# A change to a kernel

A Trainium2 kernel in raw Bass. Each change is traced through the code before it is run; then its result is given, and at the end why.

## The inputs

From the reference program:

~~~python
D_MODEL = 1024
BATCH = 1
SEQ = 512
DEPTH = 2
GRID_W = 64
CTX_LEN = 256
HEAD_DIM = 64
ATTN_HEADS = 8
KV_HEADS = 2
Q_PER_KV = ATTN_HEADS // KV_HEADS
ATTN_WIDTH = ATTN_HEADS * HEAD_DIM
KV_WIDTH = KV_HEADS * HEAD_DIM
WINDOW = 128
BLOCK = 128
FOURIER_GROUPS = 4
FOURIER_GROUP_DIM = 64
FOURIER_WIDTH = FOURIER_GROUPS * FOURIER_GROUP_DIM
CONV_GROUPS = 4
CONV_WIDTH = 256
CONV_TAPS = 3
MIX_WIDTH = ATTN_WIDTH + FOURIER_WIDTH + CONV_WIDTH
PROJ_SIZES = (ATTN_WIDTH, KV_WIDTH, KV_WIDTH, ATTN_WIDTH,
              FOURIER_WIDTH, FOURIER_WIDTH,
              CONV_WIDTH, CONV_WIDTH, CONV_WIDTH, CONV_WIDTH)
PROJ_WIDTH = 2 * ATTN_WIDTH + 2 * KV_WIDTH + 2 * FOURIER_WIDTH + 4 * CONV_WIDTH
ROPE_FREQS = HEAD_DIM // 4
ROPE_BASE = 10000.0
NORM_EPS = 1e-6
A_HEADS = 6
A_PAIRS = ((128, 1), (512, 4), (2048, 16))
B_HEADS = 4
B_QK_DIM = 32
B_V_DIM = 2 * B_QK_DIM
C_HEADS = 6
C_Q_LORA = 256
C_KV_LORA = 128
C_NOPE = 64
C_ROPE = 32
C_V = 64
ROPE_THETA = 10000.0
def setup_inputs(seed=0):
    out = dict(first_inputs(seed))
    for name, value in second_inputs(seed + 1).items():
        if name != "x":
            out[name + "_2"] = value
    return out
def setup_inputs(seed=0):
    import zlib
    import numpy as np
    out = dict(_drawn_inputs(seed))
    spreads = {}
    factors = {'b_mod': 2.918,
     'sink': 8.0,
     'conv_b': 8.0,
     'q_norm_g_2': 8.0,
     'kv_norm_g_2': 8.0,
     'diff_lambda_2': 7.142,
     'subln_g_2': 6.466}
    for name, (base, spread) in spreads.items():
        noise = np.random.default_rng([zlib.crc32(name.encode()), seed]).standard_normal(out[name].shape)
        drawn = base * np.exp(spread * noise) if base else spread * noise
        out[name] = __import__('jax').numpy.asarray(drawn.astype(out[name].dtype))
    for name, factor in factors.items():
        out[name] = (out[name] * factor).astype(out[name].dtype)
    return out
~~~

## The kernel

This version passes the check below. Parts that the changes do not touch are left out, as marked.

~~~python
from contextlib import ExitStack
import numpy as np
import concourse.bass as bass
from concourse import mybir
F32 = mybir.dt.float32
F32R = mybir.dt.float32r
ALU = mybir.AluOpType
ACT = mybir.ActivationFunctionType
AX_X = mybir.AxisListType.X
P = 128
D = 1024
KD = D // P
SEQ, CTX, DEPTH = 512, 256, 2
XT, CT = SEQ // P, CTX // P
TOK = SEQ + CTX
NT = XT + CT
# ... lines 17 to 26 left out
RAW, SPLIT = 3, 2
UP_SLOT = 1
TILE = 2048
PIECE = 512
# ... lines 31 to 35 left out
        self.sem = ctx.enter_context(nc.semaphore(name))
        self.seen = seen.setdefault(name, {})
        self.count = 0
    def nth(self, key, by=1):
        self.count += by
        self.seen[key] = self.count
        return by
    def name_latest(self, key):
        self.seen[key] = self.count
    def at(self, key):
        return self.seen.get(key, 1)
    def after(self, key):
        return self.sem, self.at(key)
def _constants():
# ... lines 50 to 59 left out
    def rotation(n, half):
        r = np.zeros((n, n), f)
        for i in range(n):
            first = (i % (2 * half)) < half
# ... lines 64 to 103 left out
def _program(nc, I, out, seen):
    ctx = ExitStack()
    with ctx:
        base = -(-nc.sbuf_base // 64) * 64
        names = {}
        def at(name, shape, off, dt=F32):
            n = 4 * int(np.prod(shape[1:]))
            assert base + off + n <= nc.sbuf_usable_end, (name, off, n)
            names[name] = (off, n)
            return nc.alloc_sbuf_tensor_at(name, shape, dt, offset=base + off)
# ... lines 114 to 133 left out
        rstd = put("rstd", [P, 16])
# ... lines 135 to 141 left out
        res = put("res", [P, XT, D])
        res_c_at = off
        res_c = put("res_c", [P, CT, D])
# ... lines 145 to 168 left out
        xn = at("xn", [P, NT, D], mix_at)
        first_hi = [at(f"first_hi{i}", [P, TILE], names["h_hi"][0] + 4 * TILE * i, F32R) for i in range(3)]
        first_lo = [at(f"first_lo{i}", [P, TILE], names["h_lo"][0] + 4 * TILE * i, F32R) for i in range(3)]
# ... lines 172 to 264 left out
        s_hi = Signal(nc, ctx, seen, "hi")
# ... lines 266 to 278 left out
        s_lo = Signal(nc, ctx, seen, "lo")
# ... lines 280 to 310 left out
        s_first_lo = Signal(nc, ctx, seen, "first_lo")
# ... lines 312 to 320 left out
        s_tile_hi = Signal(nc, ctx, seen, "tile_hi")
        s_tile_lo = Signal(nc, ctx, seen, "tile_lo")
# ... lines 323 to 330 left out
        s_vectors = Signal(nc, ctx, seen, "vectors")
# ... lines 332 to 336 left out
        s_x_landed = [Signal(nc, ctx, seen, f"x_landed{i}") for i in range(3)]
        s_xn = Signal(nc, ctx, seen, "xn")
# ... lines 339 to 343 left out
        def mod_tile(l, j):
            return ((l, "mod", j), [(lambda r: r.rearrange("p (k c) -> p k c", k=KD),
                                     cols(I["w_mod"][l], 256 * j, 256 * j + 256))], True)
        def mix_tiles(l):
            t = []
            def proj(what, parts):
                t.append(((l, *what), [(lambda r, o=o, n=n: r.rearrange("p (k c) -> p k c", k=KD)[:, :, o:o + n],
                                        cols(I["w_in"][l], a, a + n)) for o, a, n in parts], True))
# ... lines 352 to 358 left out
            for part in ("cos", "sin"):
                t.append(((l, "dft", part), [(lambda r: r.rearrange("p (k c) -> p k c", k=XT),
                                              I[f"dft_{part}{SEQ}"].rearrange("(k p) c -> p k c", p=P))], True))
            if l < DEPTH - 1:
                t.append(((l, "dft", "ctx"), [
                    (lambda r, i=i: r[:, 512 * i:512 * i + 512].rearrange("p (k c) -> p k c", k=CT),
                     I[f"dft_{part}{CTX}"].rearrange("(k p) c -> p k c", p=P))
# ... lines 366 to 373 left out
        def second_tiles(l):
            y = DEPTH + l
            t = []
            for what, *cut in SECOND:
                if what == "up":
                    up = []
                    for k in range(2):
                        w = I["w_uq_2"][l][P * k:P * k + P, :].rearrange("p (h c) -> p h c", h=C_HEADS)
# ... lines 382 to 384 left out
                    w = I["w_ukv_2"][l].rearrange("p (h c) -> p h c", h=C_HEADS)
# ... lines 386 to 389 left out
                elif what in ("c", "av"):
                    j, a, n = cut
                    t.append(((y, what, j), [(lambda r, n=n: r[:, 0:4 * n].rearrange("p (k c) -> p k c", k=4),
                                              I["w_in_2"][l][512 * j:512 * j + 512, a:a + n].rearrange("(k p) c -> p k c", p=P))], True))
                else:
                    j, a, n = cut
                    t.append(((y, what, j), [(lambda r, n=n: r[:, 0:KD * n].rearrange("p (k c) -> p k c", k=KD),
                                              cols(I["w_in_2"][l], a, a + n))], True))
            for ch in range(2):
                w = I["w_o_2"][l][:, 512 * ch:512 * ch + 512].rearrange("(k p) c -> p k c", p=P)
# ... lines 400 to 402 left out
            for j in range(FC):
                t.append(((y, "ff", j), [
                    (lambda r, i=i: r.rearrange("p (k c) -> p k c", k=KD)[:, :, P * i:P * i + P],
                     cols(I[w][l], P * j, P * j + P)) for i, w in enumerate(("w_gate_2", "w_up_2"))], True))
            for j in range(FC // 2):
                t.append(((y, "down", j), [(lambda r: r.rearrange("p (k c) -> p k c", k=2),
                                         I["w_down_2"][l][256 * j:256 * j + 256, :].rearrange("(k p) c -> p k c", p=P))], True))
            return t
        stream = []
        mods_in_attention = {0: [(0, j) for j in range(8, 12)] + [(1, j) for j in range(8)],
                             1: [(1, j) for j in range(8, 12)]}
        FIRST = [(0, "mod", j) for j in (0, 4, 1, 5, 2, 6, 3, 7)]
        for l in range(DEPTH):
            outs = [((l, "out", ch, kh), [square(I["w_out"][l], ch, kh)], True) for ch, kh in ((0, 1), (0, 0), (1, 0), (1, 1))]
# ... lines 417 to 423 stand in the diff
        place = {what: n for n, (what, _, _) in enumerate(stream)}
        splits = [what for what, _, is_split in stream if is_split and what not in FIRST]
        split_at = {what: i for i, what in enumerate(splits)}
        assert all(split_at[(DEPTH + l, "up")] % SPLIT == UP_SLOT for l in range(DEPTH))
        mods_all = FIRST + [what for what, _, _ in stream if what[1] == "mod" and what not in FIRST]
# ... lines 429 to 435 stand in the diff
            return {"c": 4 * 416, "av": 4 * 384}.get(what[1], 2 * CT * CTX if what[1:] == ("dft", "ctx") else TILE)
        landed, counts = [], [0] * RAW
        for n, (_, loads, _) in enumerate(stream):
            counts[n % RAW] += 16 * len(loads)
            landed.append(counts[n % RAW])
        landed_sems = [ctx.enter_context(nc.semaphore(f"tile_landed{r}")) for r in range(RAW)]
        def raw_of(what):
            return raw[:, place[what] % RAW, :]
        def wait_landed(eng, what):
            n = place[what]
            eng.wait_ge(landed_sems[n % RAW], landed[n])
        consts = [(rot[:], I["rot"]),
                  (cos1[:], I["cos1"]), (sin1[:], I["sin1"]),
                  (band_mid[:], I["band_mid"]), (band_first[:], I["band_first"]),
                  (sinks[:], I["sink"].rearrange("l h -> (l h)").partition_broadcast(P)),
                  (table[0:BUCKETS, :], I["rel_bias_2"]), (table[BUCKETS:, :], I["pick"]), (hot[:], I["hot"])]
        vectors = [(ident[:], I["ident"]), (fold[:], I["fold"]),
                   (vec[0:8, :], I["c"].rearrange("a (r p) -> (a r) p", p=P)),
                   (vec[8:16, :], I["c_ctx"].rearrange("(r p) -> r p", p=P))]
        VB = []
        for l in range(DEPTH):
            b0 = 16 + 48 * l
            VB.append(dict(b_mod=b0, g_pre=b0 + 24, g_post=b0 + 32, conv_w=b0 + 40, conv_b=b0 + 46))
            vectors += [(vec[b0:b0 + 24, :], I["b_mod"][l].rearrange("(r p) -> r p", p=P)),
                       (vec[b0 + 24:b0 + 32, :], I["g_pre"][l].rearrange("(r p) -> r p", p=P)),
                       (vec[b0 + 32:b0 + 40, :], I["g_post"][l].rearrange("(r p) -> r p", p=P)),
                       (vec[b0 + 40:b0 + 46, :], I["conv_w"][l].rearrange("t (r p) -> (t r) p", p=P)),
                       (vec[b0 + 46:b0 + 48, :], I["conv_b"][l].rearrange("(r p) -> r p", p=P))]
        LG = 16 + 48 * DEPTH
        vectors += [(vec[LG:LG + 4, :], I["q_norm_g_2"].rearrange("l (r p) -> (l r) p", p=P)), (vec[LG + 4:LG + 6, :], I["kv_norm_g_2"])]
        NV = LG + 6
        def units1(l):
            u = []
            for h in range(HEADS):
                b = HD * (h // 4)
                for i in range(XT + (CT if l < DEPTH - 1 else 0)):
                    vs = [v1[:, XT + j, b:b + HD] for j in range(CT)]
                    keys = [(0, SEQ, CTX)]
                    if i < XT:
                        lo, hi = max(0, i - 1), min(XT - 1, i + 1)
                        vs += [v1[:, j, b:b + HD] for j in range(lo, hi + 1)]
                        keys.append((CTX, P * lo, P * (hi - lo + 1)))
# ... lines 478 to 490 left out
        def units2():
            def unit(kind, h, i, q, k, v, mask, at_col):
                n = P * (i + 1)
                return dict(kind=kind, head=h, i=i, n=n, q=q[:, P * i:P * i + P], k=k[:, 0:n], vs=[v[:, j, HD * h:HD * h + HD] for j in range(i + 1)],
                            mask=mask[:, 384 - P * i:SEQ], col=at_col + HD * h, second=False, first=False)
            pairs, others = [], []
            for h in range(B_HEADS):
                for i in SLOT_ORDER:
                    two = [unit("b", h, i, bq[:, 2 * h + m, :], bk[:, 2 * h + m, :], vb, strip(A_HEADS + h), 384) for m in range(2)]
                    two[0]["first"], two[1]["second"] = True, True
# ... lines 501 to 514 left out
            for i, x in enumerate(u):
                x["rank"] = None
                if not x["first"]:
# ... lines 518 to 560 left out
        MOD_STEP = (4, 6)
        def tx(l, k):
            return k % 4 if l == 0 else k
        def slots(y):
            return sc, pt, 1024, (2, 1, 1, 4)
# ... lines 566 to 579 stand in the diff
                        sp.dma_start(dst, src).then_inc(s_consts.sem, 16)
                    for dst, src in ((dft_ccos[:], I["dft_ccos"]), (dft_csin[:], I["dft_csin"])):
                        sp.dma_start(dst, src).then_inc(s_wf_landed.sem, 16)
                    sp.wait_ge(s_wf_zero.sem, s_wf_zero.at(0))
                    for l in range(DEPTH):
                        for h in range(2):
                            sp.dma_start(wf[HD * h:HD * h + HD, l, :, HD * h:HD * h + HD],
                                         I["w_fourier"][l].rearrange("(c h) a b -> h a c b", h=2)[h]).then_inc(s_wf_landed.sem, 16)
                if what == (0, "bc"):
                    sp.wait_ge(s_bias_row.sem, 16)
                    for h in range(A_HEADS + B_HEADS):
                        sp.dma_start(scratch[h].rearrange("(p n) -> p n", n=SEQ + P),
                                     row[h:h + 1, :].broadcast_to((P, SEQ + P))).then_inc(s_bias_rows.sem, 16)
                if what == (1, "q", 1):
                    sp.wait_ge(s_scores.sem, s_scores.at((0, len(units1(0)) - 1)))
                    for dst, src in ((cos1[:], I["cos1"]), (sin1[:], I["sin1"])):
# ... lines 596 to 601 stand in the diff
            sp.wait_ge(s_stored.sem, 16 * XT)
# ... lines 603 to 615 stand in the diff
                if a % HALF == 0:
                    pool.wait_ge(s_tile_hi.sem, s_tile_hi.at((what, a // HALF)))
                pool.tensor_tensor(w_lo[:, i % SPLIT, a:e], raw_of(what)[:, a:e], w_hi[:, i % SPLIT, a:e].bitcast(F32),
                                   ALU.subtract).then_inc(s_tile_lo.sem, s_tile_lo.nth((what, p)))
                s_tile_lo.name_latest(what)
            def ctx_lo(l, k):
# ... lines 622 to 641 stand in the diff
            pool.memset(wf[:], 0.0).then_inc(s_wf_zero.sem, s_wf_zero.nth(0))
            for i, what in enumerate(splits):
                if i == 0:
                    continue
                if what == (1, "q", 0):
                    for t in range(NT - 1):
                        x_ = res[:, t, :] if t < XT else res_c[:, t - XT, :]
                        pool.wait_ge(s_y_gated.sem, s_y_gated.at((0, t)))
                        pool.tensor_tensor(x_, x_, y1[:, t, :], ALU.add).then_inc(s_x_final.sem, s_x_final.nth((0, t)))
                if what == (1, "kv"):
                    for k in range(KD):
                        ctx_lo(1, k)
                if what[1:] == ("o", 0, 0):
                    R = slice(HD, QC)
                    pool.wait_ge(s_kr_parts.sem, s_kr_parts.at(what[0]))
                    pool.wait_ge(s_tile_lo.sem, s_tile_lo.at(splits[i - 1]))
# ... lines 658 to 662 left out
                for p in range(-(-width(what) // PIECE)):
                    tile_lo_part(i, p)
        @block.scalar
        def _(act):
            todo = list(splits)
            def split_next(halves=(0, 1)):
                if not todo:
                    return
                what = todo[0]
                i = split_at[what]
                for n in halves:
                    if n == 0:
                        if i >= SPLIT:
                            act.wait_ge(s_mm.sem, s_mm.at(("tile", splits[i - SPLIT])))
                        wait_landed(act, what)
                    a, b = HALF * n, min(HALF * n + HALF, width(what))
                    if a < b:
                        act.activation(w_hi[:, i % SPLIT, a:b], raw_of(what)[:, a:b], ACT.Copy).then_inc(s_tile_hi.sem, s_tile_hi.nth((what, n)))
                    if n == 1:
                        s_tile_hi.name_latest(what)
                        todo.pop(0)
            def root(key, a, n):
                act.wait_ge(s_var.sem, s_var.at(key))
                act.activation(rstd[:, a:a + n], ssq[:, a:a + n], ACT.Sqrt).then_inc(s_root.sem, s_root.nth(key))
            def squares(l, t):
                src = res[:, t, :] if t < XT else res_c[:, t - XT, :]
                act.activation(xn[:, t, :], src, ACT.Square, accum_out=ssq[:, 8 + t:9 + t]).then_inc(s_ssq.sem, s_ssq.nth((l, "pre", t)))
# ... lines 690 to 704 left out
            def exp_units(y, units, at_step):
                s_, t_, width, (n_s, n_t, n_o, n_b) = slots(y)
                for step in range(len(units) + n_b - 1):
# ... lines 708 to 716 left out
                    i = step
                    if i < len(units):
                        u = units[i]
                        n = P * len(u["vs"]) + 1
                        act.wait_ge(s_scored.sem, s_scored.at((y, i)))
# ... lines 722 to 728 stand in the diff
            act.wait_ge(s_cond.sem, s_cond.at(0))
            act.activation(cond_hl[:, :, 0:2], cond[:], ACT.Copy).then_inc(s_cond_hi.sem, s_cond_hi.nth(0))
            def first_hi_part(i):
                what = FIRST[i]
                if 3 <= i < 6:
                    act.wait_ge(s_mm.sem, s_mm.at(("tile", FIRST[i - 3])))
                wait_landed(act, what)
                for n in range(2):
                    a = HALF * n
                    act.activation(first_hi[first_slot[i]][:, a:a + HALF], raw_of(what)[:, a:a + HALF],
                                   ACT.Copy).then_inc(s_tile_hi.sem, s_tile_hi.nth((what, n)))
                s_tile_hi.name_latest(what)
            def first_row(i):
                act.wait_ge(s_mm.sem, s_mm.at(("tile", FIRST[i])))
                if i >= 2:
                    act.wait_ge(s_mod.sem, s_mod.at(FIRST[i - 2]))
                act.activation(mod_row[:, i % 2, :], ps[:, ROW_BANK[i], 0:256], ACT.Copy).then_inc(s_mod_row.sem, s_mod_row.nth(FIRST[i]))
# ... lines 746 to 748 left out
            def first_rows(m):
                act.wait_ge(s_nt.sem, s_nt.at((0, 2 * m + 1)))
                for k in (2 * m, 2 * m + 1):
                    act.wait_ge(s_mod_x.sem, s_mod_x.at((0, k)))
                    if k >= 4:
                        act.wait_ge(s_lo_c.sem, s_lo_c.at((0, k - 4)))
                    act.activation(tmp_x[:, tx(0, k), :], ps[:, 3, CTX * (k % 2):CTX * (k % 2) + CTX], ACT.Identity, scale=mod_a[:, 1, k:k + 1],
# ... lines 756 to 785 stand in the diff
                nt, nc_ = (NT, TOK) if both else (XT, SEQ)
                parts = 2 if both else 1
                if l > 0:
                    for k in range(KD):
                        act.wait_ge(s_mod_x.sem, s_mod_x.at((l, k)))
# ... lines 791 to 797 left out
                def fm(what, c, func, dst, scale=1.0, n_parts=parts):
                    nonlocal n_fm
                    for part in range(n_parts):
# ... lines 801 to 804 left out
                        act.activation(dst[:, a:a + n], ps[:, b, 0:n], func, scale=scale).then_inc(s_proj.sem, s_proj.nth((l, what, c, part)))
                    n_fm += 1
                for j in range(2):
                    for c in range(2):
                        fm(("q", j), c, ACT.Copy, q1[:, 2 * j + c, :], scale=-HD ** -0.5)
                    split_next()
# ... lines 811 to 815 left out
                split_next()
# ... lines 817 to 822 left out
                split_next()
# ... lines 824 to 827 left out
                for what, func, dst in (("gf", ACT.Silu, gf), ("zc", ACT.Copy, cz), ("bc", ACT.Copy, cb)):
                    for c in range(2):
                        fm((what,), c, func, dst[:, c, :])
                    split_next()
                n_fm += 2
                split_next()
# ... lines 834 to 836 left out
                split_next()
                act.wait_ge(s_conv_gate.sem, s_conv_gate.at((l, 1)))
                for j in range(2):
                    for c in range(2):
                        fm(("ga", j), c, ACT.Silu, ga[:, 2 * j + c, :])
                    split_next()
# ... lines 843 to 847 left out
                for i in range(2):
# ... lines 849 to 855 left out
                    split_next()
                if both:
# ... lines 858 to 860 left out
                                             ACT.Copy).then_inc(s_four_out.sem, s_four_out.nth((l, i, "ctx")))
                    split_next()
# ... lines 863 to 865 left out
                def between(step):
# ... lines 867 to 872 left out
                    if step < 4:
                        act.wait_ge(s_side.sem, s_side.at((l, step)))
                        src = gf[:, step, 0:nc_] if step < 2 else cb[:, step - 2, 0:nc_]
                        act.activation(h_hi[:, 4 + step, 0:nc_], src, ACT.Copy).then_inc(s_hi.sem, s_hi.nth((l, "s", step)))
                    if step % MOD_STEP[l] == 3 and mods:
                        mod_out_row(mods.pop(0))
                        split_next((0,))
                        halves.append(step)
                    elif halves and step == halves[-1] + 2:
                        halves.pop()
                        split_next((1,))
                exp_units(l, units1(l), between)
                while mods:
                    mod_out_row(mods.pop(0))
                    split_next()
# ... lines 888 to 892 left out
                split_next()
# ... lines 894 to 900 left out
                split_next()
# ... lines 902 to 908 left out
                if both:
                    for st in range(nt + 3):
# ... lines 911 to 917 left out
                        if 0 <= t < NT:
# ... lines 919 to 923 left out
                    split_next()
                    split_next()
                else:
# ... lines 927 to 929 left out
                    split_next()
# ... lines 931 to 935 left out
                    split_next()
                    root((l, "post", 3), 3, 1)
            for l in range(DEPTH):
# ... lines 939 to 969 left out
                for dst, src in ((cos2[:], I["cos2"]), (sin2[:], I["sin2"]),
# ... lines 971 to 973 left out
                    act.dma_start(dst, src).then_inc(s_layer_consts.sem, s_layer_consts.nth(y, 16))
# ... lines 975 to 1000 left out
                act.dma_start(strips_g[:, 0, :], I["causal"]).then_inc(s_causal.sem, s_causal.nth(y, 16))
# ... lines 1002 to 1006 left out
                for what, dst, scale in (("kn", kc, 1.0), ("qn", qc, -QC ** -0.5)):
                    for c in range(3):
                        act.wait_ge(s_mm.sem, s_mm.at((y, what, c)))
                        for g in range(2):
                            act.activation(dst[0:HD, 2 * c + g, :], ps[HD * g:HD * g + HD, CB[what][c], :], ACT.Copy, scale=scale).then_inc(s_proj.sem, s_proj.nth((y, what, c, g)))
# ... lines 1012 to 1016 left out
                for step in range(STEPS):
# ... lines 1018 to 1033 left out
                    if step == 10:
                        split_next((1,))
# ... lines 1036 to 1042 left out
                for i, w in enumerate(("ln1_g_2", "ln1_b_2")):
                    act.dma_start(ln1[:, i, :], I[w][l].partition_broadcast(P)).then_inc(s_ln.sem, s_ln.nth((y, 1), 16))
                for n, k in enumerate(REST):
                    act.wait_ge(s_aot.sem, s_aot.at((y, k)))
                    act.activation(g_hi[:, CHUNKS.index(k), :], ps[:, n % 4, :], ACT.Copy).then_inc(s_hi.sem, s_hi.nth((y, "m", k)))
                    if n == 1:
                        split_next()
                split_next()
                split_next()
                for t in range(2):
                    root((y, 1, t), t, 1)
                split_next()
# ... lines 1055 to 1057 left out
                split_next()
# ... lines 1059 to 1061 left out
                for j in range(FC):
# ... lines 1063 to 1066 left out
                    split_next()
                act.wait_ge(s_lo.sem, s_lo.at((y, "f", FC - 1)))
                act.wait_ge(s_hi.sem, s_hi.at((y, "f", FC - 1)))
                for i, w in enumerate(("ln2_g_2", "ln2_b_2")):
                    act.dma_start(ln2[:, i, :], I[w][l].partition_broadcast(P)).then_inc(s_ln.sem, s_ln.nth((y, 2), 16))
                for j in range(FC // 2 - 2):
                    split_next()
                for t in range(XT):
                    if t == 2 and l + 1 < DEPTH:
                        split_next()
                        for i in range(2):
                            hi_rows(s_xt, y + 1, "t", i)
                    if t == 3 and l + 1 < DEPTH:
                        split_next()
                    root((y, 2, t), t, 1)
        @block.tensor
        def _(pe):
            emptied = {b: (s_vectors.sem, 16 * len(vectors)) for b in range(8)}
# ... lines 1085 to 1088 left out
            def need(what, upto):
                p = -(-upto // PIECE) - 1
                if pieces.get(what, -1) < p:
                    pe.wait_ge(s_tile_lo.sem, s_tile_lo.at((what, p)))
# ... lines 1093 to 1095 left out
            def mm3(o, lhs, rhs, first, last):
                pe.matmul(o, lhs[1], rhs[0], start=first, stop=False)
# ... lines 1098 to 1109 left out
            def turn_rows(turned, ready, before, y, what, t):
                pe.wait_ge(ready.sem, ready.at((before, t)))
                for g in range(2):
# ... lines 1113 to 1115 left out
                    for c in range(4):
                        m = pe.transpose(ps[:, b, P * c:P * c + P], res[:, t, P * (4 * g + c):P * (4 * g + c) + P], ident[:])
# ... lines 1118 to 1186 left out
            pe.wait_ge(s_vectors.sem, 16 * len(vectors))
# ... lines 1188 to 1190 left out
            pe.wait_ge(s_cond_lo.sem, s_cond_lo.at(0))
            pe.wait_ge(*emptied[7])
            pe.wait_ge(s_cond_rep.sem, s_cond_rep.at(0))
            def first_mod(i):
                what, o = FIRST[i], ps[:, ROW_BANK[i], 0:256]
# ... lines 1196 to 1202 stand in the diff
                        m = pe.matmul(o, cond_rep[:, k, :], (lo, hi)[part][:, 256 * k:256 * k + 256], start=part == 0 and k == 0, stop=part == 1 and k == KD - 1)
                m.then_inc(s_mm.sem, s_mm.nth(what))
                left(what)
            def first_turn(i):
                pe.wait_ge(s_mod_row.sem, s_mod_row.at(FIRST[i]))
                for c in range(2):
                    m = pe.matmul(ps[:, ROW_BANK[i], 256 + 2 * c:258 + 2 * c], mod_row[:, i % 2, P * c:P * c + P], fold[:], start=True, stop=True)
                m.then_inc(s_mod.sem, s_mod.nth(FIRST[i]))
            def turn_pair(m):
                for t in range(NT):
                    if m == 0:
                        pe.wait_ge(s_xn.sem, s_xn.at((0, t)))
                for k in (2 * m, 2 * m + 1):
                    pe.wait_ge(*emptied[k % 2])
                    emptied[k % 2] = s_mod_x.after((0, k))
                pe.wait_ge(*emptied[3])
                emptied[3] = s_mod_c.after((0, 2 * m + 1))
                for k in (2 * m, 2 * m + 1):
                    for t in range(NT):
                        o = ps[:, k % 2, P * t:P * t + P] if t < XT else ps[:, 3, CTX * (k % 2) + P * (t - XT):CTX * (k % 2) + P * (t - XT) + P]
                        x = pe.transpose(o, xn[:, t, P * k:P * k + P], ident[:])
                    x.then_inc(s_nt.sem, s_nt.nth((0, k)))
            def first_rows(k):
                what = (0, "q", 0)
                w = both_parts(begin(what), lambda r: r.rearrange("p (k c) -> p k c", k=KD))
                need(what, 256 * (k + 1))
                for part, n, a in ((0, SEQ, 0), (1, CTX, SEQ)):
                    if part == 0:
                        pe.wait_ge(s_lo.sem, s_lo.at((0, "n", k)))
                    else:
                        pe.wait_ge(s_lo_c.sem, s_lo_c.at((0, k)))
                    for c in range(2):
                        b = 4 + 2 * part + c
                        if k == 0:
                            pe.wait_ge(*emptied[b])
                            emptied[b] = s_proj.after((0, ("q", 0), c, part))
                        m = mm3(ps[:, b, 0:n], both_parts(w, lambda r: r[:, k, P * c:P * c + P]),
                                both_parts((h_hi, h_lo), lambda r: r[:, k, a:a + n]), k == 0, k == KD - 1)
                        if k == KD - 1:
# ... lines 1242 to 1266 stand in the diff
                nt, nc_ = (NT, TOK) if both else (XT, SEQ)
                parts = 2 if both else 1
                if l > 0:
                    for k in range(KD):
                        pe.wait_ge(*emptied[k % 4])
# ... lines 1272 to 1274 left out
                        for t in range(NT):
                            if k == 0:
                                pe.wait_ge(s_xn.sem, s_xn.at((l, t)))
                            o = ps[:, k % 4, P * t:P * t + P] if t < XT else ps[:, 4 + k % 2, P * (t - XT):P * (t - XT) + P]
                            m = pe.transpose(o, xn[:, t, P * k:P * k + P], ident[:])
# ... lines 1280 to 1352 left out
                for what in ("gf", "zc", "bc", "cc", "gc"):
                    w = begin((l, what))
                    for c in range(2):
                        if n_rot < 5:
# ... lines 1357 to 1360 left out
                            src = q1[:, i, 0:SEQ] if i < 4 else k1[:, 0:SEQ]
                            pe.matmul(ps[:, b, :], rot[:], src, start=True, stop=True).then_inc(s_rot.sem, s_rot.nth((l, i)))
# ... lines 1363 to 1399 left out
                        pe.wait_ge(s_four_out.sem, s_four_out.at((l, 1, c if part == 0 else "ctx")))
# ... lines 1401 to 1468 left out
            for l in range(DEPTH):
# ... lines 1470 to 1593 left out
                def mix(r):
# ... lines 1595 to 1725 left out
        def _(dve):
# ... lines 1727 to 1730 left out
            def inverse(key, a, n):
                dve.wait_ge(s_root.sem, s_root.at(key))
                step(V.reciprocal(rstd[:, a:a + n], rstd[:, a:a + n]))
            def lo_part(dst, src, hi, key, wait_key):
                dve.wait_ge(s_hi.sem, s_hi.at(wait_key))
                V.tensor_tensor(dst, src, hi.bitcast(F32), ALU.subtract).then_inc(s_lo.sem, s_lo.nth(key))
# ... lines 1737 to 1776 left out
            V.tensor_tensor(cond_hl[:, :, 2:4], cond[:], cond_hl[:, :, 0:2].bitcast(F32), ALU.subtract).then_inc(s_cond_lo.sem, s_cond_lo.nth(0))
# ... lines 1778 to 1796 left out
            def pre_norm(l, t):
                inverse((l, "pre", t), 8 + t, 1)
                src = res[:, t, :] if t < XT else res_c[:, t - XT, :]
                V.tensor_scalar(xn[:, t, :], src, rstd[:, 8 + t:9 + t], None, ALU.mult).then_inc(s_xn.sem, s_xn.nth((l, t)))
            def lo_rows(y, what, t):
                for g in range(2):
                    lo_part(g_lo[:, 4 * g:4 * g + 4, P * t:P * t + P], ps[:, bank_of(y, what, t) + g, :].rearrange("p (c n) -> p c n", c=4),
                            g_hi[:, 4 * g:4 * g + 4, P * t:P * t + P], (y, what, t, g), (y, what, t, g))
# ... lines 1805 to 1812 stand in the diff
                V.tensor_tensor(mod[:, :, 2 * j:2 * j + 2], ps[:, ROW_BANK[i], 256:260].rearrange("p (c s) -> p s c", s=2),
                                vec_t[:, VB[0]["b_mod"] + 2 * j:VB[0]["b_mod"] + 2 * j + 2].unsqueeze(1).broadcast_to((P, 2, 2)),
                                ALU.add).then_inc(s_mod_in.sem, s_mod_in.nth(i))
                if i % 2 == 1:
                    k = 2 * (i // 2)
# ... lines 1818 to 1858 stand in the diff
                nt, nc_ = (NT, TOK) if both else (XT, SEQ)
                parts = 2 if both else 1
                for st in range(KD + 2) if l > 0 else ():
                    k = st
# ... lines 1863 to 1879 left out
                for g in range(nt // 2):
                    dve.wait_ge(s_uf_hi.sem, s_uf_hi.at((l, g)))
                    V.tensor_tensor(uf_lo[:, 2 * g:2 * g + 2, :].rearrange("p t c -> p (t c)"), ps[:, (6, 7, 5)[g], :],
                                          uf_hi[:, 2 * g:2 * g + 2, :].rearrange("p t c -> p (t c)").bitcast(F32), ALU.subtract).then_inc(s_uf_lo.sem, s_uf_lo.nth((l, g)))
# ... lines 1884 to 1915 left out
                for g in range(KVH):
                    own = slice(HD * g, HD * g + HD)
                    for to in (slice(HD - HD * g, P - HD * g), own):
                        V.tensor_tensor(k_lo[g][to, :], k1[own, :], k_twice[own, g, :].bitcast(F32),
                                        ALU.subtract).then_inc(s_k_lo.sem, s_k_lo.nth((l, g)))
                        if g == 0 and to is own:
                            dve.wait_ge(s_k_lo.sem, s_k_lo.at((l, 0)))
                def q_lo(h):
                    b = HD * (h // 4)
                    dve.wait_ge(s_q_hi.sem, s_q_hi.at((l, h)))
                    V.tensor_tensor(q_parts[HD - b:2 * HD - b, h % 2, 0:nc_], q1[b:b + HD, h % 4, 0:nc_],
                                    q_parts[b:b + HD, h % 2, 0:nc_].bitcast(F32), ALU.subtract).then_inc(s_q_lo.sem, s_q_lo.nth((l, h)))
# ... lines 1928 to 1935 left out
                def side_lo(st):
# ... lines 1937 to 1939 left out
                    if 0 <= c < 4:
                        src = gf[:, c, 0:nc_] if c < 2 else cb[:, c - 2, 0:nc_]
                        lo_part(h_lo[:, 4 + c, 0:nc_], src, h_hi[:, 4 + c, 0:nc_], (l, "s", c), (l, "s", c))
# ... lines 1943 to 1965 left out
                def post_norm(t):
                    s = 0 if t < XT else 1
                    x_ = res[:, t, :] if t < XT else res_c[:, t - XT, :]
                    inverse((l, "post", t), t, 1)
                    dve.wait_ge(s_gate_b.sem, s_gate_b.at((l, s)))
                    V.scalar_tensor_tensor(y1[:, t, :], y1[:, t, :], rstd[:, t:t + 1], gate_b[:, s, :],
# ... lines 1972 to 1977 left out
                if both:
                    for st in range(nt + 3):
# ... lines 1980 to 1983 left out
                        if 0 <= st - 2 < NT:
# ... lines 1985 to 1996 left out
            for l in range(DEPTH):
# ... lines 1998 to 2002 left out
                for t in range(XT):
                    b = bank_of(y, "t", t)
                    V.tensor_scalar(c_in[:, t, 0:256], ps[:, b, 0:256], rstd[:, t:t + 1], None, ALU.mult).then_inc(s_latn.sem, s_latn.nth((y, "q", t)))
                    V.tensor_scalar(c_in[:, t, 256:384], ps[:, b, 256:384], rstd[:, 4 + t:5 + t], None, ALU.mult).then_inc(s_latn.sem, s_latn.nth((y, t)))
                V.memset(qa[HD:P, 0::2, :], 0.0).then_inc(s_padded.sem, s_padded.nth(y))
                V.memset(qa[0:HD, 1::2, :], 0.0).then_inc(s_padded.sem, s_padded.nth(y))
                for what, dst, scale in (("bq", bq, -32 ** -0.5), ("bk", bk, 1.0)):
                    for c in range(2):
                        for m in range(4):
                            dve.wait_ge(s_b_hi.sem, s_b_hi.at((y, what, c, m, True)))
                            for other in (1, 3) if what == "bq" else (2, 3):
                                own, to = slice(32 * m, 32 * m + 32), 32 * ((m + other) % 4)
                                hi = dst[own, 4 * c + m, :].bitcast(F32)
                                V.scalar_tensor_tensor(dst[to:to + 32, 4 * c + m, :], ps[own, BB[what][c], :], scale, hi,
                                                       ALU.mult, ALU.subtract).then_inc(s_b_lo.sem, s_b_lo.nth((y, what, c)))
                for i in range(3):
# ... lines 2019 to 2023 left out
                    hi, lo = (cq_hi[:, i, :], cq_lo[:, i, :]) if i < 2 else (ckv_hi[:], ckv_lo[:])
# ... lines 2025 to 2119 left out
                def norm(n, w, done, t):
# ... lines 2121 to 2123 left out
                    V.scalar_tensor_tensor(res[:, t, :], res[:, t, :], rstd[:, t:t + 1], w[:, 1, :], ALU.mult, ALU.add).then_inc(done.sem, done.nth((y, t)))
# ... lines 2125 to 2169 left out
~~~

## The check

Each version is built for the chip and then run in the instruction-level simulator with its race detector on. The run must end, and the outputs must be finite and agree with the reference within bounds. A version can fail by a data race, a semaphore race, a deadlock, NaN or inf, wrong values, a read of memory that it has not written, or a refusal by the build. The simulator fills memory that was never written with NaN and refuses most reads of bytes that still belong to an earlier tile.

## Change 1, to the kernel above

~~~diff
--- before.py
+++ after.py
@@ -417,7 +417,7 @@
             mix = mix_tiles(l)
             if l == 0:
                 first = [mod_tile(0, j) for _, _, j in FIRST]
-                mix = first[:6] + mix[:1] + first[6:] + mix[1:]
+                mix = first + mix
             stream += mix + [mod_tile(*m) for m in mods_in_attention[l]] + outs
         for l in range(DEPTH):
             stream += second_tiles(l)
@@ -429,7 +429,6 @@
         mod_at = {what: i for i, what in enumerate(mods_all)}
         first_slot = (0, 1, 2, 0, 1, 2, 3, 4)
         ROW_BANK = (4, 5, 6, 7, 2, 4, 2, 2)
-        POOL_COLS = 640
         def width(what):
             if what[1] == "up":
                 return 2 * C_HEADS * (QC + HD)
@@ -566,14 +565,14 @@
         block = ctx.enter_context(nc.Block())
         @block.sync
         def _(sp):
-            sp.dma_start(res[:, 0:2, :], I["x"][0, 0:2 * P, :].rearrange("(t p) d -> p t d", p=P)).then_inc(s_x_landed[0].sem, 16)
-            sp.dma_start(res[:, 2:4, :], I["x"][0, 2 * P:4 * P, :].rearrange("(t p) d -> p t d", p=P)).then_inc(s_x_landed[1].sem, 16)
-            sp.dma_start(res_c[:], I["ctx"][0].rearrange("(t p) d -> p t d", p=P)).then_inc(s_x_landed[2].sem, 16)
+            for dst, src in vectors[::2]:
+                sp.dma_start(dst, src).then_inc(s_vectors.sem, 16)
             for n, (what, loads, _) in enumerate(stream):
                 if n >= RAW:
-                    sp.wait_ge(s_tile_lo.sem, s_tile_lo.at(stream[n - RAW][0]))
                     if stream[n - RAW][0] in FIRST:
                         sp.wait_ge(s_first_lo.sem, s_first_lo.at(stream[n - RAW][0]))
+                    else:
+                        sp.wait_ge(s_tile_lo.sem, s_tile_lo.at(stream[n - RAW][0]))
                 if what == (0, "kv"):
                     sp.wait_ge(s_mm.sem, s_mm.at(("tile", FIRST[7])))
                     for dst, src in consts:
@@ -596,6 +595,10 @@
                         sp.dma_start(dst, src).then_inc(s_cos_again.sem, s_cos_again.nth(1, 16))
                 for into, src in loads:
                     sp.dma_start(into(raw[:, n % RAW, :]), src).then_inc(landed_sems[n % RAW], 16)
+                if n == RAW - 1:
+                    sp.dma_start(res[:, 0:2, :], I["x"][0, 0:2 * P, :].rearrange("(t p) d -> p t d", p=P)).then_inc(s_x_landed[0].sem, 16)
+                    sp.dma_start(res[:, 2:4, :], I["x"][0, 2 * P:4 * P, :].rearrange("(t p) d -> p t d", p=P)).then_inc(s_x_landed[1].sem, 16)
+                    sp.dma_start(res_c[:], I["ctx"][0].rearrange("(t p) d -> p t d", p=P)).then_inc(s_x_landed[2].sem, 16)
             for t in range(XT):
                 sp.wait_ge(s_x_final.sem, s_x_final.at((2 * DEPTH - 1, t)))
                 sp.dma_start(out[0, P * t:P * t + P, :], res[:, t, :]).then_inc(s_stored.sem, 16)
@@ -603,13 +606,6 @@
         @block.gpsimd
         def _(pool):
             pool.memset(ones[:], 1.0).then_inc(s_ones.sem, s_ones.nth(0))
-            def first_lo_part(i):
-                what, hi, lo = FIRST[i], first_hi[first_slot[i]], first_lo[first_slot[i]]
-                pool.wait_ge(s_tile_hi.sem, s_tile_hi.at((what, 0)))
-                for a in range(0, POOL_COLS, PIECE):
-                    e = min(POOL_COLS, a + PIECE)
-                    pool.tensor_tensor(lo[:, a:e], raw_of(what)[:, a:e], hi[:, a:e].bitcast(F32),
-                                       ALU.subtract).then_inc(s_tile_lo.sem, s_tile_lo.nth(what))
             def tile_lo_part(i, p):
                 what, a = splits[i], PIECE * p
                 e = min(width(what), a + PIECE)
@@ -622,20 +618,12 @@
                 pool.wait_ge(s_hi_c.sem, s_hi_c.at((l, k)))
                 pool.tensor_tensor(h_lo[:, k, SEQ:], tmp_x[:, tx(l, k), :], h_hi[:, k, SEQ:].bitcast(F32),
                                    ALU.subtract).then_inc(s_lo_c.sem, s_lo_c.nth((l, k)))
-            for i in range(6):
-                first_lo_part(i)
-            tile_lo_part(0, 0)
-            ctx_lo(0, 0)
-            ctx_lo(0, 1)
-            tile_lo_part(0, 1)
-            ctx_lo(0, 2)
-            ctx_lo(0, 3)
-            first_lo_part(6)
-            tile_lo_part(0, 2)
-            first_lo_part(7)
-            ctx_lo(0, 4)
-            ctx_lo(0, 5)
-            tile_lo_part(0, 3)
+            for m in range(3):
+                for k in (2 * m, 2 * m + 1):
+                    ctx_lo(0, k)
+                if m < 2:
+                    tile_lo_part(0, 2 * m)
+                    tile_lo_part(0, 2 * m + 1)
             ctx_lo(0, 6)
             ctx_lo(0, 7)
             pool.wait_ge(s_mm.sem, s_mm.at(("tile", FIRST[7])))
@@ -722,7 +710,7 @@
                         act.activation(s_[:, i % n_b, 0:n], s_[:, i % n_b, 0:n], ACT.Exp, bias=small[:, 0, i % 8:i % 8 + 1], scale=-1.0,
                                        accum_out=small[:, 1, i % 8:i % 8 + 1]).then_inc(s_probs.sem, s_probs.nth((y, i)))
                     at_step(step)
-            for dst, src in vectors:
+            for dst, src in vectors[1::2]:
                 act.dma_start(dst, src).then_inc(s_vectors.sem, 16)
             act.wait_ge(s_vec_t.sem, s_vec_t.at(0))
             act.activation(cond[:], vec_t[:, 0:16].rearrange("p (s k) -> p k s", s=2), ACT.Silu).then_inc(s_cond.sem, s_cond.nth(0))
@@ -756,30 +744,43 @@
                                    bias=mod[:, 1, k:k + 1]).then_inc(s_mod_c.sem, s_mod_c.nth((0, k)))
                     act.wait_ge(s_mm.sem, s_mm.at(("tile", FIRST[3 + (4 * TOK * (k + 1) - 1) // (4 * TILE)])))
                     act.activation(h_hi[:, k, 0:SEQ], tmp_n[:, k % 3, :], ACT.Copy).then_inc(s_hi.sem, s_hi.nth((0, "n", k)))
+            def first_ctx(m):
+                for k in (2 * m, 2 * m + 1):
                     ctx_hi(0, k)
+            first_hi_part(0)
+            first_hi_part(1)
+            first_hi_part(2)
+            first_row(0)
             act.wait_ge(s_x_landed[0].sem, 16)
             squares(0, 0)
             squares(0, 1)
+            first_row(1)
             act.wait_ge(s_x_landed[1].sem, 16)
             squares(0, 2)
+            first_row(2)
             act.wait_ge(s_x_landed[2].sem, 16)
             squares(0, 4)
             root((0, "pre"), 8, NT)
-            for i in range(6):
-                first_hi_part(i)
-                if i >= 2:
-                    first_row(i - 2)
+            first_hi_part(3)
+            first_hi_part(4)
+            first_hi_part(5)
+            first_row(3)
+            first_row(4)
+            first_hi_part(6)
             first_rows(0)
-            split_next()
-            first_row(4)
+            first_hi_part(7)
+            first_ctx(0)
             first_row(5)
+            first_row(6)
+            split_next((0,))
             first_rows(1)
-            first_hi_part(6)
-            first_hi_part(7)
-            first_row(6)
+            first_row(7)
+            first_ctx(1)
+            split_next((1,))
             first_rows(2)
-            first_row(7)
+            first_ctx(2)
             first_rows(3)
+            first_ctx(3)
             split_next()
             for l in range(DEPTH):
                 both = l < DEPTH - 1
@@ -1196,7 +1197,6 @@
                 hi, lo = first_hi[first_slot[i]], first_lo[first_slot[i]]
                 pe.wait_ge(*emptied[ROW_BANK[i]])
                 emptied[ROW_BANK[i]] = s_mod_in.after(i)
-                pe.wait_ge(s_tile_lo.sem, s_tile_lo.at(what))
                 pe.wait_ge(s_first_lo.sem, s_first_lo.at(what))
                 for part in range(2):
                     for k in range(KD):
@@ -1242,25 +1242,28 @@
                             m.then_inc(s_mm.sem, s_mm.nth((0, ("q", 0), c, part)))
                 if k == KD - 1:
                     left(what)
+            first_mod(0)
+            first_mod(1)
+            first_turn(0)
+            first_mod(2)
+            first_turn(1)
+            first_turn(2)
+            first_mod(3)
+            first_mod(4)
+            first_turn(3)
             turn_pair(0)
-            first_mod(0)
-            for i in range(1, 6):
-                first_mod(i)
-                first_turn(i - 1)
+            first_turn(4)
+            first_mod(5)
+            turn_pair(1)
+            first_mod(6)
             first_turn(5)
-            first_rows(0)
-            turn_pair(1)
-            first_rows(1)
-            first_mod(6)
-            first_rows(2)
+            first_mod(7)
             first_turn(6)
             turn_pair(2)
-            first_rows(3)
-            first_mod(7)
-            first_rows(4)
             first_turn(7)
+            first_rows(0)
             turn_pair(3)
-            for k in range(5, KD):
+            for k in range(1, KD):
                 first_rows(k)
             for l in range(DEPTH):
                 both = l < DEPTH - 1
@@ -1805,8 +1808,7 @@
             def first_lo_part(i):
                 what, hi, lo = FIRST[i], first_hi[first_slot[i]], first_lo[first_slot[i]]
                 dve.wait_ge(s_tile_hi.sem, s_tile_hi.at(what))
-                V.tensor_tensor(lo[:, POOL_COLS:], raw_of(what)[:, POOL_COLS:], hi[:, POOL_COLS:].bitcast(F32),
-                                ALU.subtract).then_inc(s_first_lo.sem, s_first_lo.nth(what))
+                V.tensor_tensor(lo[:], raw_of(what), hi[:].bitcast(F32), ALU.subtract).then_inc(s_first_lo.sem, s_first_lo.nth(what))
             def first_in(i):
                 j = FIRST[i][2]
                 dve.wait_ge(s_mod.sem, s_mod.at(FIRST[i]))
@@ -1818,41 +1820,58 @@
                     g = vec_t[:, VB[0]["g_pre"] + k:VB[0]["g_pre"] + k + 2].unsqueeze(1).broadcast_to((P, 2, 2))
                     dve.wait_ge(s_mod_in.sem, s_mod_in.at(i))
                     step(V.scalar_tensor_tensor(mod_a[:, :, k:k + 2], mod[:, :, KD + k:KD + k + 2], 1.0, g, ALU.add, ALU.mult))
-            def first_rows(m):
+            def first_shift(m):
                 for k in (2 * m, 2 * m + 1):
                     dve.wait_ge(s_nt.sem, s_nt.at((0, k)))
                     if k >= 3:
                         dve.wait_ge(s_lo.sem, s_lo.at((0, "n", k - 3)))
                     V.tensor_scalar(tmp_n[:, k % 3, :], ps[:, k % 2, :], mod_a[:, 0, k:k + 1], mod[:, 0, k:k + 1],
                                     ALU.mult, ALU.add).then_inc(s_mod_x.sem, s_mod_x.nth((0, k)))
+            def first_rows(m):
                 for k in (2 * m, 2 * m + 1):
                     dve.wait_ge(s_mod_x.sem, s_mod_x.at((0, k)))
                     lo_part(h_lo[:, k, 0:SEQ], tmp_n[:, k % 3, :], h_hi[:, k, 0:SEQ], (0, "n", k), (0, "n", k))
-            for t, landed_at in ((3, 1), (5, 2)):
+            def first_square(t, landed_at):
                 src = res[:, t, :] if t < XT else res_c[:, t - XT, :]
                 dve.wait_ge(s_x_landed[landed_at].sem, 16)
                 step(V.tensor_tensor_reduce(xn[:, t, :], src, src, 1.0, 0.0, ALU.mult, ALU.add, ssq[:, 8 + t:9 + t]))
+            def first_norm(t):
+                src = res[:, t, :] if t < XT else res_c[:, t - XT, :]
+                dve.wait_ge(s_x_landed[(0, 0, 1, 1, 2, 2)[t]].sem, 16)
+                V.tensor_scalar(xn[:, t, :], src, rstd[:, 8 + t:9 + t], None, ALU.mult).then_inc(s_xn.sem, s_xn.nth((0, t)))
+            first_lo_part(0)
+            first_lo_part(1)
+            first_lo_part(2)
+            first_in(0)
+            first_square(3, 1)
+            first_in(1)
+            first_in(2)
+            first_square(5, 2)
             for t in (0, 1, 2, 4):
                 dve.wait_ge(s_ssq.sem, s_ssq.at((0, "pre", t)))
             V.tensor_scalar(ssq[:, 8:8 + NT], ssq[:, 8:8 + NT], 1.0 / D, EPS, ALU.mult, ALU.add).then_inc(s_var.sem, s_var.nth((0, "pre")))
             inverse((0, "pre"), 8, NT)
-            for t in range(NT):
-                dve.wait_ge(s_x_landed[(0, 0, 1, 1, 2, 2)[t]].sem, 16)
-                src = res[:, t, :] if t < XT else res_c[:, t - XT, :]
-                V.tensor_scalar(xn[:, t, :], src, rstd[:, 8 + t:9 + t], None, ALU.mult).then_inc(s_xn.sem, s_xn.nth((0, t)))
-            for i in range(6):
-                first_lo_part(i)
-                if i >= 2:
-                    first_in(i - 2)
+            for t in range(3):
+                first_norm(t)
+            first_lo_part(3)
+            first_lo_part(4)
+            for t in range(3, NT):
+                first_norm(t)
+            first_lo_part(5)
+            first_shift(0)
+            first_lo_part(6)
             first_rows(0)
+            first_lo_part(7)
+            first_in(3)
+            first_shift(1)
             first_in(4)
             first_in(5)
             first_rows(1)
-            first_lo_part(6)
-            first_lo_part(7)
+            first_shift(2)
+            first_rows(2)
             first_in(6)
-            first_rows(2)
             first_in(7)
+            first_shift(3)
             first_rows(3)
             for l in range(DEPTH):
                 both = l < DEPTH - 1
~~~

### Trace

1. The hunks, in order.
 - Stream: the eight mod tiles now come first, then all of `mix`. This changes raw slots (`place % 3`).
 - `POOL_COLS` is removed.
 - SP: half of `vectors` is issued here. The wait before a raw slot is reused becomes either `s_first_lo` or `s_tile_lo`. The x and ctx loads move to after tile n = 2.
 - Pool: `first_lo_part` is removed, and the `ctx_lo` and `tile_lo_part` calls are reordered.
 - Scalar: the other half of `vectors`, a new `first_ctx`, and a new order of `first_hi_part`, `first_row` and `first_rows`.
 - PE: the `s_tile_lo` wait is removed. There is a new order of `first_mod`, `first_turn`, `turn_pair` and `first_rows` (banks 0-7).
 - DVE: `first_lo_part` covers the full width, `first_shift`, `first_square` and `first_norm` are separate, and the order is new.

2. Stream and raw slots. FIRST[0..7] hold n = 0..7 and (0,"q",0) holds n = 8, slot 2. At n = 3 SP waits `s_first_lo` for FIRST[0]. That DVE subtract itself waited on `s_tile_hi.at(what)`, both Scalar halves, so both readers of raw slot 0 are done. At n = 8 it waits FIRST[5], the former holder of slot 2. At n = 11 it waits `s_tile_lo` of (0,"q",0), which is not in FIRST. Closed.

3. Vectors. Are increments from two queues on one semaphore ambiguous? The consumers shown wait for `16 * len(vectors)`, the full total; `[::2]` and `[1::2]` partition the list. The Trainium skill's DMA page warns about intermediate counts only, and no printed line waits on one. Closed.

4. Does anything still expect Pool's part of the first lo tiles? DVE now writes `lo[:]` entirely. PE waits `s_first_lo.at(what)`, and SP waits only that for FIRST. Slot reuse: `first_lo_part(3)` rewrites lo slot 0. It waits `s_tile_hi` of FIRST[3], which Scalar issues after `s_mm` of ("tile", FIRST[0]). Slots 3 and 4 are made in lines left out; each is used once here.

5. Overlay of `h_hi`/`h_lo` on first_hi/first_lo. Scalar's wait index is 3 + (3072(k+1) - 1)//8192: k = 0 gives 3, k = 2 gives 4, k = 7 gives 5. Row k = 2 covers bytes 6144..9215, slots 0 and 1, last used by FIRST[3] and FIRST[4]. `first_ctx(m)` comes after `first_rows(m)` on Scalar, so it follows the same waits. DVE's `lo_part` waits `s_hi`. Closed.

6. Startup by hand.
 - Scalar does hi 0, 1, 2, then `first_row(0)`, which waits for FIRST[0]'s matmuls. DVE does lo 0, 1, 2.
 - PE: `first_mod(0)` in bank 4, `first_mod(1)` in bank 5, `first_turn(0)` after `s_mod_row`, `first_mod(2)` in bank 6, turns 1 and 2.
 - `first_row(2)` waits `s_mod` of FIRST[0], given by `first_turn(0)`. x has been issued by SP after n = 2, without needing any slot release.
 - DVE: `first_in(0)`, square 3, `first_in(1)`, `first_in(2)`, square 5, then ssq. Scalar has issued squares 0, 1, 2, 4 and waits in `root` for `s_var`. DVE gives it and takes `s_root`. No circle.

7. Next stretch.
 - Scalar: hi 3, 4, 5 (mm of tiles 0, 1, 2 done). DVE: lo 3, 4 and the norms, then lo 5.
 - PE: `first_mod(3)` in bank 7, `first_mod(4)` in bank 2, `first_turn(3)` after `first_row(3)`, then `turn_pair(0)` with all `s_xn`.
 - PE `first_turn(4)` needs `first_row(4)`, which needs `s_mod` of FIRST[2]: done. `first_mod(5)` in bank 4 waits `s_mod_in.after(0)`: done.
 - `turn_pair(1)` waits `s_mod_x` of k = 0, 1 from `first_shift(0)`, and `s_mod_c` of k = 1 from Scalar's `first_rows(0)`. Before that Scalar only needs hi 6, whose raw slot 0 is refilled once lo 3 is done. All available.

8. `first_mod(6)`: `emptied[ROW_BANK[6]]`, with ROW_BANK = (4, 5, 6, 7, 2, 4, 2, 2), is bank 2. It was set by `first_mod(4)` to `s_mod_in.after(4)`. DVE reaches `first_in(4)` after lo 6, `first_rows(0)`, lo 7, `first_in(3)` and `first_shift(1)`. Lo 7 needs Scalar's `first_hi_part(7)`, right after `first_rows(0)`. `first_shift(1)` needs `s_nt` of k = 2, 3, given by `turn_pair(1)` ahead of `first_mod(6)`. So it runs, and it records `emptied[2] = s_mod_in.after(6)`. `first_turn(5)` then follows from Scalar's `first_row(5)`.

9. `first_mod(7)`: ROW_BANK[7] is 2 again. The line `pe.wait_ge(*emptied[ROW_BANK[i]])` therefore waits `s_mod_in.after(6)`. Who gives that? Only DVE's `first_in(6)`, via `s_mod_in.nth(i)`. DVE calls `first_in` in the order 0..7, so the value is 7. `first_in(6)` begins with `dve.wait_ge(s_mod.sem, s_mod.at(FIRST[6]))`. `s_mod` for FIRST[6] is incremented by the last matmul of `first_turn(6)`. The new PE text reads:
 `first_mod(6)`, `first_turn(5)`, `first_mod(7)`, `first_turn(6)`.
 The turn stands behind the waiting `first_mod(7)` on the same engine. At that point six turns (0..5) have been issued, so `s_mod` stays at 6 while DVE needs 7, and `s_mod_in` cannot pass 6 while PE needs 7.

10. Could another path free it? `at()` returns its default 1 only for an unseen key; key 6 is named by `first_in(6)`, so with `seen` filled the threshold is 7. An unfilled table would give only provisional waits. The TensorE reorder window in the Trainium skill pulls weight loads ahead, while MATMULs stay in program order, so `first_turn(6)` cannot overtake. The former order had `first_turn(6)` before `first_mod(7)`, which satisfied this same bank wait. The circle is real.

11. Remaining places, briefly. Scalar's `first_row(7)` waits for FIRST[7]'s matmuls and stops. SP's (0,"kv") wait on `s_mm` of FIRST[7] stops too, and Pool's wait on it as well. DVE may do `first_rows(1)`, then stops in `first_shift(2)`, since `turn_pair(2)` is also behind `first_mod(7)`. Before the stop, bank 2 is guarded: `first_turn(4)` follows `s_mod_row`, and `first_mod(6)` follows `s_mod_in` 5. `first_turn` with `start=True` clears bits of a bank whose row sum is already finished and copied. `tmp_x` uses k % 4 with k = 0..3 only, before any reuse. No race is found among the printed accesses that come earlier.

12. Weighing. One fault is certain on every schedule: PE waits in `first_mod(7)` for `s_mod_in` 7, DVE waits for `s_mod` 7, and the increment lies behind PE's own wait. Nothing printed before it fails. The forecast is a hang during the opening of layer 0, with no output stored.

Verdict before the run: it deadlocks (chance of passing: 2 in 100).

### Result

The version deadlocked.

~~~text
DeadlockException: Deadlock detected!
simulate(): machine quiescent with 17 timeline(s) still parked — deadlock:
  core 0 I-1634: parked on SemWait { wait: SyncWait { sync_type: semaphore, id: 137, ant_name: Some("mm"), wait_mode: sem_ge_imm, wait_value: Some(8), wait_reg: None }, receive_overhead_ns: 4 }
  core 0 I-16814: parked on SemWait { wait: SyncWait { sync_type: semaphore, id: 144, ant_name: Some("nt"), wait_mode: sem_ge_imm, wait_value: Some(5), wait_reg: None }, receive_overhead_ns: 11 }
  core 0 I-205: parked on SemWait { wait: SyncWait { sync_type: semaphore, id: 137, ant_name: Some("mm"), wait_mode: sem_ge_imm, wait_value: Some(8), wait_reg: None }, receive_overhead_ns: 0 }
  core 0 I-4589: parked on SemWait { wait: SyncWait { sync_type: semaphore, id: 165, ant_name: Some("mod_in"), wait_mode: sem_ge_imm, wait_value: Some(7), wait_reg: None }, receive_overhead_ns: 12 }
  core 0 I-609: parked on SemWait { wait: SyncWait { sync_type: semaphore, id: 121, ant_name: Some("hi_c"), wait_mode: sem_ge_imm, wait_value: Some(3), wait_reg: None }, receive_overhead_ns: 35 }
[cut]
~~~

## Trying a fix

Step 9 found it: `I-4589`, parked on `mod_in` 7, is `first_mod(7)` awaiting bank 2; `mm` 8, `nt` 5 and `hi_c` 3 follow. The message is cut. `first_mod(7)` needs an already emptied bank; swapping it with `first_turn(6)` alone leaves DVE's `first_shift(2)` waiting for `turn_pair(2)`.

~~~diff
--- before.py
+++ after.py
@@ -429,5 +429,5 @@
         mod_at = {what: i for i, what in enumerate(mods_all)}
         first_slot = (0, 1, 2, 0, 1, 2, 3, 4)
-        ROW_BANK = (4, 5, 6, 7, 2, 4, 2, 2)
+        ROW_BANK = (4, 5, 6, 7, 2, 4, 2, 7)
         def width(what):
             if what[1] == "up":
~~~

In bank 7, `first_mod(7)` waits for `mod_in` 4, which `first_mod(6)`'s wait for 5 already covers. Turns 6 and 7 and `turn_pair(2)` can then run. `first_rows(0)` on PE waits for `mod_in` 8 before it writes bank 7, and `first_turn(7)` stands ahead of it; DVE's `first_rows(2)` needs only `turn_pair(2)` and Scalar's rows. The risk is a race further on that the hang hid, in left-out lines or in the placement of slots 3 and 4. Chance of passing: 82 in 100.

The patched version passed the check.

The run confirms that bank 7 ends this hang and that the risked race does not appear in the simulator; the patched version was not run on a chip. The patch cures the fault and keeps every reordered call. PE's `first_rows(0)` now also waits on bank 7 for `first_in(7)`, which stands behind DVE's `first_rows(2)`. "needs only `turn_pair(2)` and Scalar's rows" names what DVE takes directly; Scalar's rows in turn wait for `first_row(7)` ahead of them and for Pool's `s_lo_c` of k = 0 and 1.

## Why change 1 failed

A wait cannot be met by an increment that stands behind it on the same engine, directly or through another engine's order. The rule comes from the code. The Trainium skill's hang-debugging page names unsatisfiable waits as a cause of hangs, so a chip would hang too (not run).

Before the change, PE ran `first_turn(6)` and `turn_pair(2)` ahead of `first_mod(7)`, and DVE ran `first_in(6)` ahead of its own `first_rows(2)`. With bank 2 kept, that DVE order matters as well: Scalar's `first_rows(2)`, which feeds DVE's, stands behind `first_row(7)`.

The trace in hindsight. The verdict was right, and step 9 decided it.

Step 12 is false in "DVE waits for `s_mod` 7": DVE very likely stops earlier, in `first_shift(2)`, as step 11 itself had said; that wait is for `nt` 5, as in the message, and `turn_pair(2)`, which would give it, also stands behind `first_mod(7)`. Step 11 is false in "Pool's wait on it as well": Pool very likely stops earlier, in `ctx_lo(0, 2)`, because Scalar's `first_ctx(1)` stands behind `first_row(7)`. The two `mm` 8 waits fit Scalar and SP.

The result settles step 10's doubt about an unfilled table: the threshold was 7. Step 4 left the making of slots 3 and 4 to unprinted lines; the verdict does not rest on them, and the patched version passed with them as they are.

To carry over. When an engine's calls are reordered, write down for each buffer used twice, here a PSUM bank, which increment frees it. Then check that whatever the waiting engine itself must give before that increment can come, directly or through other engines, is issued ahead of the waiting call; here that includes a turn and a transpose pair.
